# A change to a kernel

A Trainium2 kernel in raw Bass. Each change is traced through the code before it is run; then its result is given, and at the end why.

## The inputs

From the reference program:

~~~python
D_MODEL = 1024
BATCH = 1
SEQ = 256
DEPTH = 1
DEC_BATCH = 8
DEC_SEQ = 8
PAST_LEN = 1024
PAGE_SIZE = 128
HEAD_DIM = 64
N_FOX_HEADS = 8
N_MOBA_HEADS = 8
FOX_WIDTH = N_FOX_HEADS * HEAD_DIM
MOBA_WIDTH = N_MOBA_HEADS * HEAD_DIM
IN_WIDTH = 3 * FOX_WIDTH + N_FOX_HEADS + 3 * MOBA_WIDTH
FOX_QBLOCK = 128
MOBA_BLOCK = 256
MOBA_TOPK = 3
MOBA_QCHUNK = 16
T5_BUCKETS = 32
T5_MAX_DIST = 128
N_GROUPS = 4
EXPERTS_PER_GROUP = 8
N_EXPERTS = N_GROUPS * EXPERTS_PER_GROUP
TOPK_IN_GROUP = 2
D_EXPERT = D_MODEL // 4
MOE_ROW_BLOCK = 128
RMS_EPS = 1e-6
kernel_name = 'hymba_fox_moba_hmoe_decode_step'
~~~

The reference program's inputs, by name, type and shape:

~~~text
x_prompt: float32 [1, 256, 1024]
x_sample: float32 [8, 8, 1024]
cache_fox_k: float32 [1, 80, 128, 8, 64]
cache_fox_v: float32 [1, 80, 128, 8, 64]
cache_fox_logf: float32 [1, 80, 128, 8]
cache_moba_k: float32 [1, 80, 128, 8, 64]
cache_moba_v: float32 [1, 80, 128, 8, 64]
page_table: int32 [8, 8]
c_prompt: float32 [1, 1024]
c_sample: float32 [8, 1024]
w_ada: float32 [1, 1024, 6144]
b_ada: float32 [1, 6144]
g_attn: float32 [1, 1024]
w_in: float32 [1, 1024, 3080]
b_forget: float32 [1, 8]
g_out_fox: float32 [1, 512]
g_out_moba: float32 [1, 512]
t5_bias: float32 [32, 8]
w_out: float32 [1, 1024, 1024]
g_ffn: float32 [1, 1024]
w_router_group: float32 [1, 1024, 4]
b_router_group: float32 [1, 4]
w_router_expert: float32 [1, 1024, 32]
b_router_expert: float32 [1, 32]
w1: float32 [1, 32, 1024, 256]
w3: float32 [1, 32, 1024, 256]
w2: float32 [1, 32, 256, 1024]
g_final: float32 [1024]
~~~

## The kernel

This version passes the check below. Parts that the changes do not touch are left out, as marked.

~~~python
from contextlib import ExitStack
import numpy as np
import concourse.bass as bass
from concourse import mybir
F32 = mybir.dt.float32
I32 = mybir.dt.int32
U32 = mybir.dt.uint32
ALU = mybir.AluOpType
ACT = mybir.ActivationFunctionType
AX = mybir.AxisListType
P = 128
D = 1024
KC = D // P
NP = 256
NB = 8
NQ = 8
NS = NB * NQ
NT = NP + NS
TILES = [(0, P), (P, P), (2 * P, NS)]
H = 8
HD = 64
W = H * HD
PC = W // P
PAGES = 8
# ... lines 25 to 30 left out
DE = 256
FC = DE // P
BLK = 64
# ... lines 34 to 36 left out
BUCKETS = 32
# ... lines 38 to 74 left out
def make_distance_onehot():
    dist = np.concatenate([REV - 1 - np.arange(REV), np.arange(FWD)])
    half = BUCKETS // 2
# ... lines 78 to 84 left out
def trunk_kernel(nc, ins, outs):
# ... lines 86 to 89 left out
    n_phys = cache_fox_k.shape[1]
    cache_k, cache_v = [cache_fox_k, cache_moba_k], [cache_fox_v, cache_moba_v]
# ... lines 92 to 94 left out
    with ExitStack() as ctx:
        def sb(name, shape, dt=F32):
            return ctx.enter_context(nc.sbuf_tensor(name, shape, dt))
        def sem(name):
            return ctx.enter_context(nc.semaphore(name))
        RS = 3
        SLOT = 8 * D
# ... lines 102 to 104 left out
        slot = [ring[:, i * SLOT:(i + 1) * SLOT] for i in range(RS)]
# ... lines 106 to 114 left out
        oT = hT
        cst = sb("cst", [P, NCONST])
        def const(name, rows=P):
            a, b = CONST[name]
            return cst[0:rows, a:b] if a < NCONST else early[0:rows, a - NCONST:b - NCONST]
        ident, ones = const("ident"), const("ones")
# ... lines 121 to 127 left out
        t5_far = sb("t5_far", [P, H])
        rstd = sb("rstd", [P, NT])
        lfT = sb("lfT", [H, NT])
        lft = sb("lft", [P, 3, H])
        table = sb("table", [1, NB * PAGES], I32)
        def region(a, n):
            return work[:, a:a + n]
# ... lines 135 to 141 stand in the diff
        pr_pt = region(13056, 2 * 384).rearrange("p (a n) -> p a n", a=2)
        moba_tab = region(14336, H * NP).rearrange("p (h t) -> p h t", h=H)
        s_tile = region(14336, 512)
        p_tile = region(14912, 2 * 576).rearrange("p (a n) -> p a n", a=2)
        q_cur = region(16384, 2 * 512).rearrange("p (g c n) -> p g c n", g=2, c=16)
        fox_tab0 = region(16384, H * P).rearrange("p (h t) -> p h t", h=H)
        logf_raw = region(16384, 512)
        logf_tb = region(16896, 512)
        suffix = region(17408, 512)
        far_tab = region(17920, 512)
        own = region(18432, 1024).rearrange("p (g h t) -> p g h t", g=2, h=H)
        x_tok = region(10240, 3 * D).rearrange("p (t d) -> p t d", t=3)
# ... lines 154 to 171 left out
        y_a = region(0, 3 * D).rearrange("p (t d) -> p t d", t=3)
        y_b = region(3 * D, 2 * D + D // 2)
        y_b3 = [region(3072, D), region(4096, D), region(17408, D)]
        small = sb("small", [P, 640])
        silu_cT = small[:, 560:560 + KC * NSEQ].rearrange("p (k s) -> p k s", k=KC)
        gt_sum = small[:, 0:128]
        eq4 = small[:, 128:384]
        mx_a = region(16064, 256)
        mx_b = sb("mx_b", [P, P])
        mx_col = sb("mx_col", [64, 1])
        mx_diag = work[0:64, 14848:14912]
        drop = small[:, 384:448]
# ... lines 184 to 189 stand in the diff
        rt = sb("rt", [P, 280])
        g8 = rt[:, 0:24].rearrange("p (t n) -> p t n", t=3)
        gm8 = rt[:, 24:48].rearrange("p (t n) -> p t n", t=3)
        e8 = rt[:, 48:72].rearrange("p (t n) -> p t n", t=3)
        em8 = rt[:, 72:96].rearrange("p (t n) -> p t n", t=3)
        gidf = rt[:, 96:120].rearrange("p (t n) -> p t n", t=3)
        eidf = rt[:, 120:144].rearrange("p (t n) -> p t n", t=3)
# ... lines 197 to 225 left out
        mr = [rstd[:], region(16896, NT)]
        e_sig = work[0:BLK, 17408:17408 + 2 * DE].rearrange("p (a n) -> p a n", a=2)
        hid = region(17408 + 2 * DE, 2 * DE).rearrange("p (a n) -> p a n", a=2)
        hid_t = region(18752, 2 * FC * BLK).rearrange("p (a f t) -> p a f t", a=2, f=FC)
        ov_st = rt[0:1, 252:253]
        start_i = sb("start_i", [1, NE], I32)
        ov_i = sb("ov_i", [1, 2 * MAXOV], I32)
        nov_i = sb("nov_i", [1, 1], I32)
# ... lines 234 to 239 stand in the diff
        table_in, cst_in, c_in, par_in, x_in, small_in = [sem(n) for n in (
            "table_in", "cst_in", "c_in", "par_in", "x_in", "small_in")]
        names = """c_exp c_silu ada_half ada_mm ada_row mod_tp head_tp head_ev x_tp x_ev_a x_ev_v sq_done ssq_done
# ... lines 243 to 254 stand in the diff
            def __init__(self, c, turn=None):
                self.c, self.turn = c, turn
                self.u = c if turn is None else turn * 6 + c
                self.b = c // 2 if turn is None else turn * 3 + c // 2
                self.g = self.par = c % 2
                self.slot = c % RS
            def step(self, n):
                return Unit(self.c + n, self.turn)
            def count(self, fox, moba):
                v = (self.c // 2) * (fox + moba) + (self.c % 2) * fox
                return v if self.turn is None else self.turn * 3 * (fox + moba) + v
            def times(self, n, more=0):
                return self.u * n + more
            def in_slot(self, more):
                n = self.c // RS + more
                return n if self.turn is None else self.turn * 2 + n
        NU = 2 * NB
# ... lines 272 to 274 left out
        def proj_evac(r):
# ... lines 276 to 278 left out
            g, t = d
            n = TILES[t][1]
            return v_tok[0:n, g, t, :], ps[r % 4][0:n, :], 1.0
        def tok_evac(r):
            t, hf = r % 6 // 2, r % 2
            n = TILES[t][1]
            return (x_tok2, h_tok)[r // 6][0:n, t, 512 * hf:512 * hf + 512], ps[4 + r % 4][0:n, :]
# ... lines 286 to 294 stand in the diff
        @block.sync
        def _(sp):
            sp.dma_start(c_row[0:1, :], c_prompt).then_inc(c_in, 16)
            sp.dma_start(c_row[1:NSEQ, :], c_sample).then_inc(c_in, 16)
            sp.dma_start(cst[:], consts[:, 0:NCONST]).then_inc(cst_in, 16)
            ada = w_ada[0].rearrange("(k p) e -> p k e", p=P)
            win = w_in[0].rearrange("(k p) e -> p k e", p=P)
            for n in range(9):
                if n >= RS:
                    sp.wait_ge(ring_free[n % RS], n // RS)
                sv = slot[n % RS].rearrange("p (k e) -> p k e", k=KC)
                if n in WIN_AT:
                    at = 0
                    for c0, w in WIN_AT[n]:
                        sp.dma_start(sv[:, :, at:at + w], win[:, :, c0:c0 + w]).then_inc(ring_in[n % RS], 16)
                        at += w
                elif n == 0:
                    sp.dma_start(sv[:, :, 0:512], ada[:, :, 0:512]).then_inc(S["ada_half"], 16)
                    sp.dma_start(sv[:, :, 512:], ada[:, :, 512:D]).then_inc(ring_in[0], 16)
                else:
# ... lines 315 to 337 stand in the diff
            def load_expert(e, k, s, inc):
                sp.dma_start(w13_of[k][:, :, 0:DE], w1[0, e].rearrange("(k p) n -> p k n", p=P)).then_inc(inc, 16)
                sp.dma_start(w13_of[k][:, :, DE:], w3[0, e].rearrange("(k p) n -> p k n", p=P)).then_inc(inc, 16)
                sp.dma_start(w2_of[k], w2[0, e].rearrange("(k p) n -> p k n", p=P)).then_inc(inc, 16)
            for e, need in ((0, [(0, 9)]), (1, [(2, 8)]), (2, [(0, 9), (1, 9)]), (3, [(1, 9), (2, 8)])):
                for s, n in need:
                    sp.wait_ge(ring_free[s], n)
                load_expert(e, e, None, exp_in[e])
            def expert_at(w, e, pat):
                return w[0, bass.ds(e, 1)].rearrange(pat, p=P)
            def load_expert_dyn(e, k, inc):
                sp.dma_start(w13_of[k][:, :, 0:DE], expert_at(w1, e, "o (k p) n -> p (o k) n")).then_inc(inc, 16)
                sp.dma_start(w13_of[k][:, :, DE:], expert_at(w3, e, "o (k p) n -> p (o k) n")).then_inc(inc, 16)
                sp.dma_start(w2_of[k], expert_at(w2, e, "o (k p) n -> p (o k) n")).then_inc(inc, 16)
            with sp.Fori(0, NE // ES - 1) as turn:
                for k in range(ES):
                    sp.wait_ge(exp_free[k], turn + 1)
                    load_expert_dyn(turn * ES + ES + k, k, exp_in[k])
            sp.wait_ge(S["tabs"], 1)
            nov = sp.value_load(nov_i[0:1, 0:1], min_val=0, max_val=MAXOV)
            with sp.If(nov > 0):
                with sp.Fori(0, nov) as i:
                    e = sp.value_load(ov_i[0:1, bass.ds(i + MAXOV, 1)], min_val=0, max_val=NE - 1)
                    sp.wait_ge(exp_free[0], i + NE // ES)
                    load_expert_dyn(e, 0, S["ov_in"])
            sp.wait_ge(S["out_dma"], 16 * 14)
            sp.wait_ge(S["fin_out"], 16 * 3)
        @block.gpsimd
        def _(pool):
            pool.dma_start(table[:], page_table.rearrange("(o b) p -> o (b p)", o=1)).then_inc(table_in, 16)
# ... lines 368 to 379 left out
            nc.gpsimd.memset(zeros, 0.0).then_inc(S["zero_set"], 1)
            pool.wait_ge(S["zero_set"], 1)
            pool.dma_start(scr_y[NE * BLK:, :].rearrange("(j p) d -> p j d", p=BLK),
                           zeros.unsqueeze(1).broadcast_to([BLK, MAXOV, D])).then_inc(S["zero_dma"], 16)
# ... lines 384 to 396 left out
            nc.gpsimd.memset(q_cur, 0.0).then_inc(S["qcur_init"], 1)
            pool.wait_ge(S["qcur_init"], 1)
            pool.wait_ge(S["qrep_a"], 1)
            qr = q_rep.rearrange("p g b h e i -> p g b (h e) i")
            def unit_query(u):
                if u.c >= 2:
                    pool.wait_ge(S["scores"], u.times(1, -1))
# ... lines 404 to 407 left out
                last.then_inc(S["qcur"], 1)
# ... lines 409 to 415 left out
            pool.wait_ge(S["wo_done"], 1)
            nc.gpsimd.iota(iota_s, pattern=[[1, ASSIGN]], base=0, channel_multiplier=0,
                           allow_small_or_imprecise_dtypes=True).then_inc(S["iota_done"], 1)
# ... lines 419 to 426 left out
                nc.gpsimd.tensor_copy(h_cur[:, par], h_sort[:, :, bass.ds(r, BLK)]).then_inc(S["hx"], 1)
# ... lines 428 to 438 left out
                    nc.gpsimd.tensor_copy(h_cur[:, 0], h_sort[:, :, bass.ds(r, BLK)]).then_inc(S["ov_hx"], 1)
# ... lines 440 to 448 left out
        def _(act):
            at = 0
# ... lines 451 to 471 left out
            for k in range(0, KC, 2):
                act.wait_ge(S["x_tp"], k + 1)
                nc.scalar.copy(xT[:, k, :], ps[k % 4][:, 0:NT]).then_inc(S["x_ev_a"], 1)
# ... lines 475 to 479 left out
            def ada_evac(r):
                act.wait_ge(*ada_full(r))
                nc.scalar.copy(ada_row[r // 4 > 0][:, r % 2, :], ps[6 + r % 2][0:NSEQ, :]).then_inc(S["ada_row"], 1)
# ... lines 483 to 506 left out
            for g, (kp, ks_, vp, vs) in enumerate(((o_fk_p, o_fk_s, o_fv_p, o_fv_s),
# ... lines 508 to 510 left out
                for t in range(2):
                    act.dma_start(vpv[:, t, :], v_tok[:, g, t, :]).then_inc(S["out_dma"], 16)
# ... lines 513 to 522 left out
            act.dma_start(o_fl_s[0].rearrange("b i h -> (b i) h"), lft[0:NS, 2, :]).then_inc(S["out_dma"], 16)
            act.wait_ge(S["f_ready"], 2)
            act.dma_start(scr_f, work[0:H, 15500:15500 + NP]).then_inc(S["f_dma"], 16)
# ... lines 526 to 542 left out
            for b in range(NB):
                act.dma_start(own[NQ * b:NQ * b + NQ, 1, :, NQ * b:NQ * b + NQ],
                              shifted(384 + NQ, NQ, NQ)
                              ).then_inc(S["own_dma"], 16)
            for r in range(8, 12):
                ada_evac(r)
            for n in range(16):
                act.wait_ge(S["pr_max"], 3 * (n + 1))
                for j in range(2):
                    a, b = (0, P) if j == 0 else (P, 3 * P)
                    last = nc.scalar.activation(pr_s[:, n % 2, a:b], pr_s[:, n % 2, a:b], ACT.Exp,
                                                bias=pr_m[:, n % 2, j:j + 1], accum_out=pr_l[:, n % 2, j:j + 1])
# ... lines 555 to 570 stand in the diff
                nc.scalar.activation(sq[:, k, :], oT[:, k, :], ACT.Square).then_inc(S["osq"], 1)
            for g in range(2):
                act.wait_ge(S["var_done"], 2 + g)
                nc.scalar.activation(mr[g], mr[g], ACT.Sqrt).then_inc(S["sqrt_done"], 1)
            for k in range(KC):
                act.wait_ge(S["wo_done"], k + 1)
                nc.scalar.activation(sq[:, k, :], xT[:, k, :], ACT.Square).then_inc(S["sq2"], 1)
            act.wait_ge(S["var_done"], 4)
            nc.scalar.activation(rstd[:], rstd[:], ACT.Sqrt).then_inc(S["sqrt_done"], 1)
            act.dma_start(seq_oh, seq_onehot).then_inc(S["seq_in"], 16)
            act.wait_ge(S["lg_ready"], 1)
            nc.scalar.activation(gex, gex, ACT.Exp).then_inc(S["r_a"], 1)
            act.wait_ge(S["lg_ready"], 2)
            nc.scalar.activation(tex, tex, ACT.Exp).then_inc(S["r_a"], 1)
            for r in range(0, 12, 2):
                act.wait_ge(S["htok_tp"], r + 1)
                dst, src = tok_evac(r)
                nc.scalar.copy(dst, src).then_inc(S["htok_ev"], 1)
            for k in range(KC):
                act.wait_ge(S["sort_mm"], k + 1)
                nc.scalar.copy(h_sort[:, k, 0:512], ps[2 * (k % 2)][:, 0:512]).then_inc(S["sort_a"], 1)
            for r in range(6):
                act.wait_ge(S["gt_mm"], r + 1)
                t, hf = r // 2, r % 2
                n = TILES[t][1]
                nc.scalar.copy(g_tok[0:n, t, 512 * hf:512 * hf + 512], ps[4 + r % 2][0:n, :]).then_inc(S["gt_ev"], 1)
            act.wait_ge(S["onehot"], 6)
            act.wait_ge(S["sort_mm"], KC)
            act.dma_start(gfin, g_final.rearrange("(o d) -> o d", o=1).partition_broadcast(P)
                          .rearrange("p o n -> p (o n)")).then_inc(S["gf_in"], 16)
            def block_exp(e, par, hidden_full, done):
                act.wait_ge(hidden_full, e + 1)
                nc.scalar.activation(e_sig[:, par, :], ps[par][0:BLK, 0:DE], ACT.Exp, scale=-1.0).then_inc(done, 1)
            def block_turned(e, par):
                act.wait_ge(S["hid_tp"], e + 1)
                nc.scalar.copy(hid_t[:, par, :, :], ps[6][:, 0:FC * P].rearrange("p (f t) -> p f t", f=FC)[:, :, 0:BLK]
                               ).then_inc(S["hid_t"], 1)
            def block_y_act(e, par, before):
                act.wait_ge(S["y_mm"], e + 1)
                if before is not None:
                    act.wait_ge(S[f"y_dma{par}"], before * 16)
                nc.scalar.copy(y_st[0:BLK, par, 0:512], ps[2 + 2 * par][0:BLK, :]).then_inc(S["y_ev_a"], 1)
            def store_block(e, par):
                act.wait_ge(S["y_ev_a"], e + 1)
                act.wait_ge(S["y_ev_v"], e + 1)
                act.dma_start(scr_y[bass.ds(e * BLK, BLK), :], y_st[0:BLK, par, :]).then_inc(S[f"y_dma{par}"], 16)
# ... lines 617 to 633 left out
            with act.If(nov > 0):
                with act.Fori(0, nov) as i:
                    block_exp(i, 0, S["ov_h"], S["ov_exp"])
                    block_turned(i + NE, 0)
                    act.wait_ge(S["y_dma0"], i * 16 + 16 * (NE // 2))
                    act.wait_ge(S["ov_y"], i + 1)
                    nc.scalar.copy(y_st[0:BLK, 0, 0:512], ps[2][0:BLK, :]).then_inc(S["y_ev_a"], 1)
                    store_block(i + NE, 0)
            for t, (_, n) in enumerate(TILES):
                act.wait_ge(S["fin_sq"], 2 * t + 2)
                nc.scalar.activation(ss_f[0:n, t:t + 1], ss_f[0:n, t:t + 1], ACT.Sqrt).then_inc(S["fin_sqrt"], 1)
            act.wait_ge(S["fin_v"], 2)
            act.dma_start(y_prompt[0].rearrange("(t p) d -> p t d", p=P)[:, 0], x_tok2[:, 0, :]
                          ).then_inc(S["fin_out"], 16)
            act.wait_ge(S["fin_v"], 4)
            act.dma_start(y_prompt[0].rearrange("(t p) d -> p t d", p=P)[:, 1], x_tok2[:, 1, :]
                          ).then_inc(S["fin_out"], 16)
            act.wait_ge(S["fin_v"], 6)
            act.dma_start(y_sample.rearrange("b i d -> (b i) d"), x_tok2[0:NS, 2, :]).then_inc(S["fin_out"], 16)
        @block.vector
        def _(v):
# ... lines 655 to 682 left out
            def modulate(x, m_scale, m_shift, signal):
                sv = x[:, :, NP:].rearrange("p k (b i) -> p k b i", b=NB)
# ... lines 685 to 724 left out
            nc.vector.tensor_tensor_scan(f_cum[:, 0:P], const("ones", H), lfT[:, 0:P], 0.0, ALU.mult, ALU.add
                                         ).then_inc(S["f_ready"], 1)
            v.wait_ge(S["f_ready"], 1)
            nc.vector.tensor_tensor_scan(f_cum[:, P:NP], const("ones", H), lfT[:, P:NP], f_cum[:, P - 1:P],
                                         ALU.mult, ALU.add).then_inc(S["f_ready"], 1)
# ... lines 730 to 733 left out
            nc.vector.tensor_copy(bias_rows[:, 384 + NQ:], ps[5][0:H, REV:REV + FWD]).then_inc(S["t5_ev"], 1)
# ... lines 735 to 738 left out
            nc.vector.tensor_copy(lft[0:NS, 2, :], ps[6][0:NS, 2 * H:3 * H]).then_inc(S["lf_ev"], 1)
            v.wait_ge(S["zero_dma"], 16)
# ... lines 741 to 748 left out
            v.wait_ge(S["logf_in"], 16 * NB * PAGES)
# ... lines 750 to 799 left out
            def prompt_norm(n):
                v.wait_ge(S["pr_exp"], 2 * n + 2)
                link(nc.vector.reciprocal(pr_l[:, n % 2, :], pr_l[:, n % 2, :]))
# ... lines 803 to 805 left out
            def prompt_out(n):
                v.wait_ge(S["pr_pv"], n + 1)
                rows = slice(64 * (n % 2), 64 * (n % 2) + 64)
                nc.vector.tensor_copy(oT[rows, n // 2, 0:NP], ps[4 + n % 2][rows, 0:NP]).then_inc(S["pr_out"], 1)
            for n in range(16 + 2):
                if n < 16:
                    prompt_max(n)
                if 1 <= n < 17:
# ... lines 814 to 836 stand in the diff
                    nc.vector.tensor_reduce(gt_sum.rearrange("p (c i) -> p c i", c=16),
                                            bank[:, :].rearrange("p (c t i) -> p c i t", c=16, t=4),
                                            AX.X, ALU.add).then_inc(S["gt_ready"], 1)
                    tt(s_tile, bank[:, :], far_tab, ALU.add).then_inc(S["s_added"], 1)
                else:
                    d = suffix.rearrange("p (b c) -> p b c", b=NB)[:, bass.ds(u.b, 1), :] \
# ... lines 843 to 852 stand in the diff
                    g4 = ps[2][:, 0:256].rearrange("p (n c) -> p n c", n=4)
                    e4 = eq4.rearrange("p (n c) -> p n c", n=4)
                    ulink(nc.vector.tensor_reduce(drop, ps[2][:, 0:256].rearrange("p (n c) -> p c n", n=4), AX.X,
                                                  ALU.min))
                    ulink(tt(e4, g4, drop.unsqueeze(1).broadcast_to([P, 4, 64]), ALU.is_le))
                    ulink(tt(e4, e4, const("block_no").unsqueeze(2).broadcast_to([P, 4, 64]), ALU.mult))
                    ulink(nc.vector.tensor_reduce(drop, eq4.rearrange("p (n c) -> p c n", n=4), AX.X, ALU.max))
                    for q in range(2):
                        ulink(ts(pen[:, q, :], drop, const("block_id")[:, q:q + 1], NEG, ALU.is_equal, ALU.mult))
                    for q in range(2):
# ... lines 863 to 914 stand in the diff
                for c in range(PC):
                    k = g * PC + c
                    stt(oT[:, k, :], oT[:, k, :], parT[:, 64 + k:65 + k], mr[g], ALU.mult, ALU.mult
                        ).then_inc(S["on_done"], 1)
            gate = modT[:, MOD_GATE1 * KC:(MOD_GATE1 + 1) * KC, :]
            so = region(17408, NS)
            for k in range(KC):
                v.wait_ge(S["wo_mm"], k + 1)
                bank = ps[2 + k % 4]
                link(tt(so.rearrange("p (b i) -> p b i", b=NB), bank[:, NP:NT].rearrange("p (b i) -> p b i", b=NB),
                        gate[:, k, 1:].unsqueeze(2).broadcast_to([P, NB, NQ]), ALU.mult))
                link(tt(xT[:, k, NP:], xT[:, k, NP:], so, ALU.add))
                stt(xT[:, k, 0:NP], bank[:, 0:NP], gate[:, k, 0:1], xT[:, k, 0:NP], ALU.mult, ALU.add
                    ).then_inc(S["wo_done"], 1)
            v.wait_ge(S["ssq2"], 1)
# ... lines 930 to 932 left out
            v.wait_ge(S["r_mm"], 1)
# ... lines 934 to 944 left out
            tt(gex, lg[:, :, 0:NG], gm8[:, :, 0:1].broadcast_to([P, 3, NG]), ALU.subtract).then_inc(S["lg_ready"], 1)
# ... lines 946 to 956 left out
            tt(tex.unsqueeze(2), em8[:, :, 1:2], em8[:, :, 0:1], ALU.subtract).then_inc(S["lg_ready"], 1)
# ... lines 958 to 963 left out
            tt(Asum, A[:, 0], A[:, 1], ALU.add).then_inc(S["sel_rdy"], 1)
            v.wait_ge(S["r_a"], 2)
# ... lines 966 to 970 left out
            for r in range(1, 12, 2):
                v.wait_ge(S["htok_tp"], r + 1)
                dst, src = tok_evac(r)
                nc.vector.tensor_copy(dst, src).then_inc(S["v_moe"], 1)
            link(nc.vector.memset(ones32, 1.0))
            v.wait_ge(S["rank_mm"], 1)
# ... lines 977 to 1014 left out
            nc.vector.tensor_copy(nov_i[:], ov_hi[:, NE - 1:NE]).then_inc(S["tabs"], 1)
# ... lines 1016 to 1030 left out
            nc.vector.tensor_copy(g2_row[:, 512:], ps[7][0:NSEQ, :]).then_inc(S["g2_ev"], 1)
# ... lines 1032 to 1044 left out
                nc.vector.tensor_copy(y_st[0:BLK, par, 512:], ps[3 + 2 * par][0:BLK, :]).then_inc(S["y_ev_v"], 1)
# ... lines 1046 to 1062 left out
                    nc.vector.tensor_copy(y_st[0:BLK, 0, 512:], ps[3][0:BLK, :]).then_inc(S["y_ev_v"], 1)
# ... lines 1064 to 1082 left out
        def _(pe):
            mm, tp = nc.tensor.matmul, nc.tensor.transpose
# ... lines 1085 to 1141 left out
            for r, (transposed, item, col, d) in enumerate(PROJ):
# ... lines 1143 to 1147 left out
                for k in range(KC):
# ... lines 1149 to 1155 left out
                    if r in (8, 15) and k == 0:
                        last.then_inc(ring_free[(item - 1) % RS], 1)
                last.then_inc(S["proj_mm"], 1)
            pe.wait_ge(S["f_ready"], 2)
            for t, (t0, n) in enumerate(TILES):
                last = tp(ps[6][0:n, t * H:(t + 1) * H], lfT[:, t0:t0 + n], const("ident", H)[:, 0:H])
                if t == 0:
                    last.then_inc(ring_free[4 % RS], 1)
# ... lines 1164 to 1179 left out
            for g in range(2):
                for h in range(H):
                    rows = slice(64 * (h % 2), 64 * (h % 2) + 64)
# ... lines 1183 to 1188 left out
            later = small[:, 128:256].rearrange("p (c h) -> p c h", c=16)
            bank = ps[5][:, :].rearrange("p (c t h) -> p c t h", c=16, t=4)
# ... lines 1191 to 1202 left out
            def prompt_scores(n):
                rows, c = head_rows(n)
# ... lines 1205 to 1210 left out
                mm(ps[n % 2][:, P:3 * P], q[:, P:NP], k[:, 0:NP], start=True, stop=True).then_inc(S["pr_smm"], 1)
# ... lines 1212 to 1218 left out
            def prompt_pv(n):
                rows, _ = head_rows(n)
# ... lines 1221 to 1227 left out
                cols = slice(n % H * HD, (n % H + 1) * HD)
                o = ps[4 + n % 2]
                mm(o[rows, 0:P], v_tok[:, n // H, 0, cols], pr_pt[:, n % 2, 0:P], start=True, stop=True)
                mm(o[rows, P:NP], v_tok[:, n // H, 0, cols], pr_pt[:, n % 2, P:NP], start=True, stop=False)
                mm(o[rows, P:NP], v_tok[:, n // H, 1, cols], pr_pt[:, n % 2, NP:3 * P], start=False, stop=True
                   ).then_inc(S["pr_pv"], 1)
            for n in range(16 + 2):
                if n < 16:
                    prompt_scores(n)
                if 1 <= n < 17:
# ... lines 1238 to 1255 stand in the diff
                mm(ps[2][:, P:2 * P], const("half1"), gt_sum, start=True, stop=True).then_inc(S["gate_mm"], 1)
            def unit_max(u):
                pe.wait_ge(S["max_part"], u.times(1, 1))
                tp(ps[3][:, 0:P], mx_b[:], ident).then_inc(S["max_t"], 1)
            def unit_bcast(u):
                pe.wait_ge(S["diag"], u.times(1, 1))
# ... lines 1262 to 1313 stand in the diff
                    pe.wait_ge(S["wo_done"], m - 3)
                for k in range(KC):
                    last = mm(ps[2 + m % 4][:, 0:NT], wv[:, k, m * P:(m + 1) * P], oT[:, k, :],
                              start=(k == 0), stop=(k == KC - 1))
                last.then_inc(S["wo_mm"], 1)
            sum_squares(0, sq, range(KC), S["sq2"], 0, S["ssq2"], ring_free[1])
            pe.wait_ge(S["h2_done"], KC)
            for t, (t0, n) in enumerate(TILES):
                for k in range(KC):
                    last = mm(ps[1][0:n, 36 * t:36 * t + 36], hT[:, k, t0:t0 + n], wr[:, k, :],
                              start=(k == 0), stop=(k == KC - 1))
            last.then_inc(S["r_mm"], 1)
            for r in range(12):
# ... lines 1327 to 1329 left out
                if r == 0:
                    pe.wait_ge(S["wo_done"], KC)
                if r >= 4:
                    pe.wait_ge(S["htok_ev" if r % 2 == 0 else "v_moe"], (r - 4) // 2 + 1)
                for c in range(4):
                    last = tp(ps[4 + r % 4][0:n, c * P:(c + 1) * P], src[:, 4 * hf + c, t0:t0 + n], ident)
                last.then_inc(S["htok_tp"], 1)
            pe.wait_ge(S["sel_rdy"], 1)
# ... lines 1338 to 1343 left out
            last.then_inc(S["rank_mm"], 1)
            pe.wait_ge(S["tabs"], 1)
            pe.wait_ge(S["htok_ev"], 6)
            pe.wait_ge(S["v_moe"], 6)
            for k in range(KC):
                if k >= 2:
                    pe.wait_ge(S["sort_a"], k - 1)
                    pe.wait_ge(S["sort_v"], k - 1)
                for lo, hi, bank in ((0, 512, 2 * (k % 2)), (512, ASSIGN, 2 * (k % 2) + 1)):
                    for t, (_, n) in enumerate(TILES):
                        if k == 0 and lo == 0:
                            pe.wait_ge(S["onehot"], 2 * t + 2)
                        last = mm(ps[bank][:, 0:hi - lo], h_tok[0:n, t, k * P:(k + 1) * P], place1[0:n, t, lo:hi],
                                  start=(t == 0), stop=(t == 2))
                last.then_inc(S["sort_mm"], 1)
# ... lines 1359 to 1361 left out
            last.then_inc(S["g2_tp"], 1)
            pe.wait_ge(S["g2_ev"], 1)
            pe.wait_ge(S["seq_in"], 16)
            for r in range(6):
                t, hf = r // 2, r % 2
                t0, n = TILES[t]
                if r >= 2:
                    pe.wait_ge(S["gt_ev"], r - 1)
                mm(ps[4 + r % 2][0:n, :], seq_oh[:, t0:t0 + n], g2_row[:, 512 * hf:512 * hf + 512],
                   start=True, stop=True).then_inc(S["gt_mm"], 1)
            pe.wait_ge(S["gt_ev"], 6)
# ... lines 1373 to 1377 left out
            def block_turn(par):
                for f in range(FC):
                    last = tp(ps[6][:, f * P:(f + 1) * P], hid[:, par, f * P:(f + 1) * P], ident)
                last.then_inc(S["hid_tp"], 1)
# ... lines 1382 to 1389 left out
            def step_hidden(e, k, turn):
                pe.wait_ge(exp_in[k], turn * 48 + 48)
                pe.wait_ge(S["hx"], e + 1)
# ... lines 1393 to 1452 left out
~~~

## The check

Each version is built for the chip and then run in the instruction-level simulator with its race detector on. The run must end, and the outputs must be finite and agree with the reference within bounds. A version can fail by a data race, a semaphore race, a deadlock, NaN or inf, wrong values, a read of memory that it has not written, or a refusal by the build. The simulator fills memory that was never written with NaN and refuses most reads of bytes that still belong to an earlier tile.

## Change 1, to the kernel above

~~~diff
--- before.py
+++ after.py
@@ -135,7 +135,9 @@
         qkT = region(0, 16 * NT).rearrange("p (c t) -> p c t", c=16)
         v_tok = region(5120, 6 * W).rearrange("p (g t n) -> p g t n", g=2, t=3)
         q_rep = region(8192, 2 * D).rearrange("p (g b h e i) -> p g b h e i", g=2, b=NB, h=H, e=2)
-        kt = region(10240, 4096).rearrange("p (q n) -> p q n", q=2)
+        kt = [region(at, 4096).rearrange("p (q n) -> p q n", q=2) for at in (10240, 1024)]
+        s_nat = region(0, 512)
+        o_nat = region(512, P)
         k_out = region(10240, 6 * W).rearrange("p (g t n) -> p g t n", g=2, t=3)
         fox_tab = region(10240, H * NP).rearrange("p (h t) -> p h t", h=H)
         pr_s = region(12288, 2 * 384).rearrange("p (a n) -> p a n", a=2)
@@ -184,6 +186,7 @@
         pen = small[:, 448:576].rearrange("p (q n) -> p q n", q=2)
         rsum = small[:, 576:640]
         p_half = sb("p_half", [P, 256])
+        l_part = p_half[:, 0:128].rearrange("p (a n) -> p a n", a=2)
         pr_m = sb("pr_m", [P, 2, 2])
         pr_l = sb("pr_l", [P, 2, 2])
         lg = small[:, 0:108].rearrange("p (t n) -> p t n", t=3)
@@ -234,6 +237,7 @@
         assert MAXOV == 9
         ps = [ctx.enter_context(nc.psum_tensor(f"ps{i}", [P, 512], F32)) for i in range(8)]
         ring_in = [sem(f"ring_in{i}") for i in range(RS)]
+        pages_v_in = [sem(f"pages_v_in{i}") for i in range(RS)]
         ring_free = [sem(f"ring_free{i}") for i in range(RS)]
         exp_in = [sem(f"exp_in{i}") for i in range(ES)]
         exp_free = [sem(f"exp_free{i}") for i in range(ES)]
@@ -243,12 +247,12 @@
             var_done sqrt_done mod_ev h_done fg_mm fg_v fg_a proj_mm proj_a proj_v ktok_tp ktok_ev out_dma
             lf_tp lf_ev f_ready f_dma t5_mm t5_ev w_dma tab_dma own_init own_dma own_mm own_done logf_in
             logf_pre suf_mm suf_done pr_smm pr_max pr_exp pr_norm pr_tp pr_pt pr_pv pr_out qrep_a qrep_p
-            qcur_init qcur scores kt_ready s_added gt_ready gate_mm max_part max_t diag max_bc p_sub p_exp
-            p_add lsum pv o_done vl vlc vlp hx osq ossq on_done wo_mm wo_done sq2 ssq2 h2_done r_mm
-            lg_ready sel_rdy rank_mm tabs onehot iota_done htok_tp htok_ev g2_tp g2_ev gt_mm gt_ev sort_mm
-            sort_a sort_v h_mm h_exp hid hid_tp hid_t y_mm y_ev_a y_ev_v y_dma0 y_dma1 v_moe ov_in ov_hx
-            ov_h ov_exp ov_hid ov_y gather_a gather_b gf_in zero_set zero_dma fin_sq fin_sqrt fin_v fin_out
-            seq_in pad_done r_a""".split()
+            qcur_init qcur scores kt_ready s_added s_copied s_turned o_copied o_turned o_init gt_ready
+            gate_mm max_part max_t diag max_bc p_sub p_exp p_add lsum pv o_done vl vlc vlp hx osq ossq
+            on_done wo_mm wo_done sq2 ssq2 h2_done r_mm lg_ready sel_rdy rank_mm tabs onehot iota_done
+            htok_tp htok_ev g2_tp g2_ev gt_mm gt_ev sort_mm sort_a sort_v h_mm h_exp hid hid_tp hid_t y_mm
+            y_ev_a y_ev_v y_dma0 y_dma1 v_moe ov_in ov_hx ov_h ov_exp ov_hid ov_y gather_a gather_b gf_in
+            zero_set zero_dma fin_sq fin_sqrt fin_v fin_out seq_in pad_done r_a""".split()
         S = {n: sem(n) for n in names}
         block = ctx.enter_context(nc.Block())
         class Unit:
@@ -286,9 +290,9 @@
         ADA_AT = [0, 1, 5, 6, 7, 8]
         WIN_AT = {2: [(0, 1024)], 3: [(1024, 512), (1544, 512)], 4: [(2056, 1024)]}
         WLOADS = [4, 3, 3]
-        def unit_loads(u):
-            n = 16 * (WLOADS[u.slot] + 2 * PAGES * (u.c // RS + 1))
-            return n if u.turn is None else u.turn * (2 * 16 * 2 * PAGES) + n
+        def key_loads(u):
+            n = 16 * (WLOADS[u.slot] + PAGES * (u.c // RS + 1))
+            return n if u.turn is None else u.turn * (2 * 16 * PAGES) + n
         def ada_full(r):
             n = ADA_AT[r // 2]
             return (S["ada_mm"], r // 2 + 1) if r % 2 == 0 else (ring_free[n % RS], n // RS + 1)
@@ -315,23 +319,39 @@
                     m = ADA_AT.index(n)
                     sp.dma_start(sv, ada[:, :, m * D:(m + 1) * D]).then_inc(ring_in[n % RS], 16)
             sp.wait_ge(table_in, 16)
-            def load_unit(u):
+            def pages(u):
+                for a in range(PAGES):
+                    yield a, sp.value_load(table[0:1, bass.ds(u.b * PAGES + a, 1)], min_val=0, max_val=n_phys - 1)
+            def load_keys(u, first):
                 kd = slot[u.slot][:, 0:4096].rearrange("p (a n) -> p a n", a=PAGES)
+                for a, page in pages(u):
+                    if a == 0:
+                        if first:
+                            sp.wait_ge(ring_free[u.slot], 3)
+                        else:
+                            sp.wait_ge(S["kt_ready"], u.times(2, -4))
+                    sp.dma_start(kd[:, a, :], cache_k[u.g][0, bass.ds(page, 1)].rearrange("r t h d -> (r t) (h d)")
+                                 ).then_inc(ring_in[u.slot], 16)
+            def load_values(u):
                 vd = slot[u.slot][:, 4096:].rearrange("p (q t n) -> p q t n", q=2, t=4)
-                for a in range(PAGES):
-                    r = sp.value_load(table[0:1, bass.ds(u.b * PAGES + a, 1)], min_val=0, max_val=n_phys - 1)
+                for a, page in pages(u):
                     if a == 0:
                         sp.wait_ge(ring_free[u.slot], u.in_slot(3))
-                    sp.dma_start(kd[:, a, :], cache_k[u.g][0, bass.ds(r, 1)].rearrange("r t h d -> (r t) (h d)")
-                                 ).then_inc(ring_in[u.slot], 16)
                     sp.dma_start(vd[32 * (a % 4):32 * (a % 4) + 32, a // 4, :, :],
-                                 cache_v[u.g][0, bass.ds(r, 1)].rearrange("r (t l) h d -> (r l) t (h d)", t=4)
-                                 ).then_inc(ring_in[u.slot], 16)
+                                 cache_v[u.g][0, bass.ds(page, 1)].rearrange("r (t l) h d -> (r l) t (h d)", t=4)
+                                 ).then_inc(pages_v_in[u.slot], 16)
+            load_keys(Unit(0), True)
+            for c in range(2):
+                load_keys(Unit(c + 1), True)
+                load_values(Unit(c))
             with sp.Fori(0, 2) as turn:
                 for j in range(6):
-                    load_unit(Unit(j, turn))
-            for c in range(12, NU):
-                load_unit(Unit(c))
+                    u = Unit(2 + j, turn)
+                    load_keys(u.step(1), False)
+                    load_values(u)
+            load_keys(Unit(15), False)
+            load_values(Unit(14))
+            load_values(Unit(15))
             sp.wait_ge(ring_free[1], 8)
             sp.dma_start(slot[1].rearrange("p (k e) -> p k e", k=KC),
                          w_out[0].rearrange("(k p) e -> p k e", p=P)).then_inc(ring_in[1], 16)
@@ -555,16 +575,33 @@
                     last.then_inc(S["pr_exp"], 1)
                 act.wait_ge(S["pr_tp"], n + 1)
                 nc.scalar.copy(pr_pt[:, n % 2, :], ps[2 + n % 2][:, 0:384]).then_inc(S["pr_pt"], 1)
+            def copy_scores(u):
+                act.wait_ge(S["scores"], u.times(1, 1))
+                nc.scalar.copy(s_nat, ps[0][:, :]).then_inc(S["s_copied"], 1)
             def unit_exp(u):
                 act.wait_ge(S["p_sub"], u.times(3, 3))
                 nc.scalar.activation(p_tile[:, u.par, :], p_tile[:, u.par, :], ACT.Exp).then_inc(S["p_exp"], 1)
+            def copy_output(u):
+                act.wait_ge(S["pv"], u.times(1, 1))
+                nc.scalar.copy(o_nat, ps[6][:, 0:P]).then_inc(S["o_copied"], 1)
+            copy_scores(Unit(0))
             for c in range(2):
+                copy_scores(Unit(c + 1))
                 unit_exp(Unit(c))
+                if c:
+                    copy_output(Unit(0))
             with act.Fori(0, 2) as turn:
                 for j in range(6):
-                    unit_exp(Unit(2 + j, turn))
+                    u = Unit(2 + j, turn)
+                    copy_scores(u.step(1))
+                    unit_exp(u)
+                    copy_output(u.step(-1))
             for c in range(14, NU):
+                if c + 1 < NU:
+                    copy_scores(Unit(c + 1))
                 unit_exp(Unit(c))
+                copy_output(Unit(c - 1))
+            copy_output(Unit(NU - 1))
             act.wait_ge(S["o_done"], 2 * NU)
             act.wait_ge(S["pr_out"], 16)
             for k in range(KC):
@@ -814,23 +851,25 @@
                     prompt_norm(n - 1)
                 if n >= 2:
                     prompt_out(n - 2)
-            LINKS = (3, 11)
+            LINKS = (2, 10)
             sv = s_tile.rearrange("p (q h t i) -> p q h t i", q=2, h=H, t=4)
             def transpose_keys(u, q):
                 if q == 0:
-                    v.wait_ge(ring_in[u.slot], unit_loads(u))
-                nc.vector.transpose(kt[:, q, :].rearrange("p (c a l) -> p a c l", c=16, a=4),
+                    v.wait_ge(ring_in[u.slot], key_loads(u))
+                    if u.c >= 2:
+                        v.wait_ge(S["scores"], u.times(1, -1))
+                nc.vector.transpose(kt[u.par][:, q, :].rearrange("p (c a l) -> p a c l", c=16, a=4),
                                     slot[u.slot][:, 2048 * q:2048 * q + 2048]
                                     .rearrange("p (a c l) -> p a c l", c=16, a=4)).then_inc(S["kt_ready"], 1)
-            def unit_scores(u, nxt, prev):
+            def unit_softmax(u, later, old):
                 moba = u.g == 1
                 did = [0]
                 def ulink(ins):
                     did[0] += 1
                     ins.then_inc(S["vlc"], 1)
                     v.wait_ge(S["vlc"], u.count(*LINKS) + did[0])
-                bank = ps[u.par]
-                v.wait_ge(S["scores"], u.times(1, 1))
+                bank = ps[1]
+                v.wait_ge(S["s_turned"], u.times(1, 1))
                 if u.c >= 1:
                     v.wait_ge(S["p_sub"], u.times(3))
                 if moba:
@@ -843,10 +882,8 @@
                         .rearrange("p o c -> p (o c)").unsqueeze(2).broadcast_to([P, 64, NQ])
                     tt(s_tile.rearrange("p (c i) -> p c i", c=64), bank[:, :].rearrange("p (c i) -> p c i", c=64),
                        d, ALU.add).then_inc(S["s_added"], 1)
-                if prev is not None:
-                    prev_add(prev)
-                if nxt is not None:
-                    transpose_keys(nxt, 0)
+                if moba and later is not None:
+                    transpose_keys(later, 0)
                 v.wait_ge(S["s_added"], u.times(1, 1))
                 if moba:
                     v.wait_ge(S["gate_mm"], u.count(0, 1) + 1)
@@ -863,52 +900,57 @@
                         ulink(tt(sv[:, q], sv[:, q], pen[:, q, :].rearrange("p (h i) -> p h i", h=H).unsqueeze(2)
                                  .broadcast_to([P, H, 4, NQ]), ALU.add))
                 own_u = own[:, u.g, :, bass.ds(u.b * NQ, NQ)]
-                ulink(tt(mx_a, s_tile[:, 0:256], s_tile[:, 256:512], ALU.max))
-                ulink(nc.vector.tensor_reduce(mx_b[:, 0:64].rearrange("p (h i) -> p h i", h=H),
-                                              mx_a.rearrange("p (h t i) -> p h i t", h=H, t=4), AX.X, ALU.max))
                 mb = mx_b[:, 0:64].rearrange("p (h i) -> p h i", h=H)
+                ulink(nc.vector.tensor_reduce(mb, s_tile.rearrange("p (q h t i) -> p h i q t", q=2, h=H, t=4),
+                                              AX.XY, ALU.max))
                 tt(mb, mb, own_u, ALU.max).then_inc(S["max_part"], 1)
-                if nxt is not None:
-                    transpose_keys(nxt, 1)
+                if later is not None:
+                    if not moba:
+                        transpose_keys(later, 0)
+                    transpose_keys(later, 1)
                 v.wait_ge(S["max_t"], u.times(1, 1))
                 ulink(nc.vector.reduce_max(mx_col[:], ps[3][0:64, 0:P], AX.X))
                 assert did[0] == LINKS[u.g]
                 ts(mx_diag[:], const("ident", 64)[:, 0:64], mx_col[:, 0:1], None, ALU.mult).then_inc(S["diag"], 1)
-                if prev is not None:
-                    prev_out(prev)
+                if old is not None:
+                    unit_output(old)
                 v.wait_ge(S["max_bc"], u.times(1, 1))
                 m = ps[4][:, 0:64].rearrange("p (h i) -> p h i", h=H)
                 pt = p_tile[:, u.par, :]
                 for q in range(2):
-                    tt(pt[:, 256 * q:256 * q + 256].rearrange("p (h t i) -> p h t i", h=H, t=4), sv[:, q],
+                    tt(pt[:, 256 * q:256 * q + 256].rearrange("p (t h i) -> p h t i", h=H, t=4), sv[:, q],
                        m.unsqueeze(2).broadcast_to([P, H, 4, NQ]), ALU.subtract).then_inc(S["p_sub"], 1)
                 tt(pt[:, 512:576].rearrange("p (h i) -> p h i", h=H), own_u, m, ALU.subtract).then_inc(S["p_sub"], 1)
-            def prev_add(u):
                 v.wait_ge(S["p_exp"], u.times(1, 1))
-                tt(p_half[:], p_tile[:, u.par, 0:256], p_tile[:, u.par, 256:512], ALU.add).then_inc(S["p_add"], 1)
-            def prev_out(u):
+                nc.vector.tensor_reduce(l_part[:, u.par, :], pt.rearrange("p (s n) -> p n s", s=9), AX.X, ALU.add
+                                        ).then_inc(S["p_add"], 1)
+            def unit_output(u):
                 v.wait_ge(S["lsum"], u.times(1, 1))
-                nc.vector.reciprocal(rsum, ps[5][:, 64 * u.par:64 * u.par + 64]).then_inc(S["vlp"], 1)
+                nc.vector.reciprocal(rsum, ps[5][:, 0:64]).then_inc(S["vlp"], 1)
                 v.wait_ge(S["vlp"], u.times(1, 1))
-                v.wait_ge(S["pv"], u.times(1, 1))
+                v.wait_ge(S["o_turned"], u.times(1, 1))
+                o = ps[5][:, P:2 * P].rearrange("p (c r i) -> p c r i", c=4, r=4)
                 for r in range(2):
                     rows = slice(64 * r, 64 * r + 64)
-                    tt(oT[rows, 4 * u.g:4 * u.g + 4, bass.ds(u.b * NQ + NP, NQ)],
-                       ps[6 + u.par][rows, 0:64].rearrange("p (c r i) -> p c r i", c=4, r=2)[:, :, r, :],
+                    tt(oT[rows, 4 * u.g:4 * u.g + 4, bass.ds(u.b * NQ + NP, NQ)], o[rows, :, r, :],
                        rsum[rows, :].rearrange("p (c r i) -> p c r i", c=4, r=2)[:, :, r, :], ALU.mult
                        ).then_inc(S["o_done"], 1)
-            transpose_keys(Unit(0), 0)
-            transpose_keys(Unit(0), 1)
+            nc.vector.memset(ps[6][:, 0:P], 0.0).then_inc(S["o_init"], 1)
+            v.wait_ge(S["pr_pv"], 16)
+            v.wait_ge(S["qcur"], 1)
             for c in range(2):
-                unit_scores(Unit(c), Unit(c + 1), Unit(c - 1) if c else None)
+                for q in range(2):
+                    transpose_keys(Unit(c), q)
+            for c in range(2):
+                unit_softmax(Unit(c), Unit(c + 2), None)
             with v.Fori(0, 2) as turn:
                 for j in range(6):
                     u = Unit(2 + j, turn)
-                    unit_scores(u, u.step(1), u.step(-1))
-            unit_scores(Unit(14), Unit(15), Unit(13))
-            unit_scores(Unit(15), None, Unit(14))
-            prev_add(Unit(15))
-            prev_out(Unit(15))
+                    unit_softmax(u, u.step(2), u.step(-2))
+            for c in range(14, NU):
+                unit_softmax(Unit(c), None, Unit(c - 2))
+            for c in range(14, NU):
+                unit_output(Unit(c))
             for g in range(2):
                 v.wait_ge(S["ossq"], g + 1)
                 inv_rms(mr[g], ps[g][:, 0:NT], W)
@@ -1238,18 +1280,28 @@
                     prompt_transpose(n - 1)
                 if n >= 2:
                     prompt_pv(n - 2)
-            def unit_scores(u):
-                pe.wait_ge(S["qcur"], u.times(1, 1))
-                if u.c >= 2:
-                    pe.wait_ge(S["s_added"], u.times(1, -1))
-                ktv = kt.rearrange("p q (c n) -> p q c n", c=16)
-                for q in range(2):
-                    pe.wait_ge(S["kt_ready"], u.times(2, q + 1))
-                    for h in range(H):
-                        for e in range(2):
-                            last = mm(ps[u.par][:, (q * H + h) * 32:(q * H + h + 1) * 32], ktv[:, q, 2 * h + e, :],
-                                      q_cur[:, u.g, 2 * h + e, :], start=(e == 0), stop=(e == 1))
-                last.then_inc(S["scores"], 1)
+            def unit_scores(u, quarter):
+                if quarter == 0:
+                    pe.wait_ge(S["qcur"], u.times(1, 1))
+                    pe.wait_ge(S["kt_ready"], u.times(2, 2))
+                ktv = kt[u.par].rearrange("p q (c n) -> p q c n", c=16)
+                for h in (2 * quarter, 2 * quarter + 1):
+                    rows = slice(32 * (h % 4), 32 * (h % 4) + 32)
+                    o = ps[0][rows, h // 4 * 256:h // 4 * 256 + 256].rearrange("p (q n) -> p q n", q=2)
+                    for e in range(2):
+                        last = mm(o, q_cur[:, u.g, 2 * h + e, :], ktv[:, :, 2 * h + e, :], start=(e == 0),
+                                  stop=(e == 1))
+                if quarter == 3:
+                    last.then_inc(S["scores"], 1)
+            def turn_scores(u):
+                pe.wait_ge(S["s_copied"], u.times(1, 1))
+                if u.c >= 1:
+                    pe.wait_ge(S["s_added"], u.times(1))
+                for half in range(2):
+                    for q in range(2):
+                        at = (q * 2 + half) * P
+                        last = tp(ps[1][:, at:at + P], s_nat[:, (half * 2 + q) * P:(half * 2 + q + 1) * P], ident)
+                last.then_inc(S["s_turned"], 1)
             def unit_gate(u):
                 pe.wait_ge(S["gt_ready"], u.count(0, 1) + 1)
                 mm(ps[2][:, 0:P], const("half0"), gt_sum, start=True, stop=True)
@@ -1262,52 +1314,71 @@
                 mm(ps[4][:, 0:64], const("ones", 64), mx_diag[:], start=True, stop=True).then_inc(S["max_bc"], 1)
             def unit_sum(u):
                 pe.wait_ge(S["p_add"], u.times(1, 1))
-                o = ps[5][:, 64 * u.par:64 * u.par + 64]
-                ph = p_half[:].rearrange("p (h t i) -> p h t i", h=H, t=4)
-                for t in range(4):
-                    mm(o.rearrange("p (h i) -> p h i", h=H), ones, ph[:, :, t, :], start=(t == 0), stop=False)
-                mm(o, ones, p_tile[:, u.par, 512:576], start=False, stop=True).then_inc(S["lsum"], 1)
-            def unit_pv(u):
-                pe.wait_ge(S["p_exp"], u.times(1, 1))
-                if u.c >= 2:
-                    pe.wait_ge(S["o_done"], u.times(2, -2))
+                if u.c >= 1:
+                    pe.wait_ge(S["o_done"], u.times(2))
+                mm(ps[5][:, 0:64], ones, l_part[:, u.par, :], start=True, stop=True).then_inc(S["lsum"], 1)
+            def unit_pv(u, c):
+                if c == 0:
+                    pe.wait_ge(S["p_exp"], u.times(1, 1))
+                    pe.wait_ge(pages_v_in[u.slot], u.in_slot(1) * (16 * PAGES))
+                    if u.c >= 1:
+                        pe.wait_ge(S["o_copied"], u.times(1))
                 vv = slot[u.slot][:, 4096:].rearrange("p (g n) -> p g n", g=8)
-                pt = p_tile[:, u.par, 0:512].rearrange("p (q h t i) -> p q h t i", q=2, h=H, t=4)
-                for c in range(PC):
-                    o = ps[6 + u.par][:, 16 * c:16 * c + 16]
-                    for j in range(8):
-                        last = mm(o.rearrange("p (h i) -> p h i", h=2), vv[:, j, c * P:(c + 1) * P],
-                                  pt[:, j // 4, 2 * c:2 * c + 2, j % 4, :], start=(j == 0), stop=False)
-                    if c == PC - 1:
-                        last.then_inc(ring_free[u.slot], 1)
-                    last = mm(o, v_tok[0:NS, u.g, 2, c * P:(c + 1) * P], p_tile[0:NS, u.par, 512 + 16 * c:528 + 16 * c],
-                              start=False, stop=True)
-                last.then_inc(S["pv"], 1)
-            def unit_step(u, prev):
-                unit_scores(u)
+                o = ps[6][32 * c:32 * c + 16, 0:P]
+                for j in range(8):
+                    last = mm(o, p_tile[:, u.par, 64 * j + 16 * c:64 * j + 16 * c + 16], vv[:, j, c * P:(c + 1) * P],
+                              start=(j == 0), stop=False)
+                if c == PC - 1:
+                    last.then_inc(ring_free[u.slot], 1)
+                last = mm(o, p_tile[0:NS, u.par, 512 + 16 * c:528 + 16 * c], v_tok[0:NS, u.g, 2, c * P:(c + 1) * P],
+                          start=False, stop=True)
+                if c == PC - 1:
+                    last.then_inc(S["pv"], 1)
+            def turn_output(u):
+                pe.wait_ge(S["o_copied"], u.times(1, 1))
+                tp(ps[5][:, P:2 * P], o_nat, ident).then_inc(S["o_turned"], 1)
+            def unit_step(u, nxt, prev, old):
+                turn_scores(u)
+                if nxt is not None:
+                    unit_scores(nxt, 0)
+                if old is not None:
+                    turn_output(old)
                 if u.g == 1:
                     unit_gate(u)
+                if nxt is not None:
+                    unit_scores(nxt, 1)
+                    unit_scores(nxt, 2)
+                unit_max(u)
+                if nxt is not None:
+                    unit_scores(nxt, 3)
                 if prev is not None:
-                    unit_pv(prev)
-                unit_max(u)
+                    unit_pv(prev, 0)
+                unit_bcast(u)
                 if prev is not None:
+                    for c in range(1, PC):
+                        unit_pv(prev, c)
                     unit_sum(prev)
-                unit_bcast(u)
             pe.wait_ge(S["pr_out"], 16)
+            pe.wait_ge(S["o_init"], 1)
+            for quarter in range(4):
+                unit_scores(Unit(0), quarter)
             for c in range(2):
-                unit_step(Unit(c), Unit(c - 1) if c else None)
+                unit_step(Unit(c), Unit(c + 1), Unit(c - 1) if c else None, None)
             with pe.Fori(0, 2) as turn:
                 for j in range(6):
                     u = Unit(2 + j, turn)
-                    unit_step(u, u.step(-1))
+                    unit_step(u, u.step(1), u.step(-1), u.step(-2))
             for c in range(14, NU):
-                unit_step(Unit(c), Unit(c - 1))
-            unit_pv(Unit(NU - 1))
-            unit_sum(Unit(NU - 1))
+                unit_step(Unit(c), Unit(c + 1) if c + 1 < NU else None, Unit(c - 1), Unit(c - 2))
+            turn_output(Unit(14))
+            for c in range(PC):
+                unit_pv(Unit(15), c)
+            unit_sum(Unit(15))
+            turn_output(Unit(15))
             for g in range(2):
                 sum_squares(g, sq, range(g * PC, (g + 1) * PC), S["osq"], 0, S["ossq"])
             pe.wait_ge(S["on_done"], KC)
-            pe.wait_ge(ring_in[1], 16 * (WLOADS[1] + 2 * PAGES * 5 + 1))
+            pe.wait_ge(ring_in[1], 16 * (WLOADS[1] + PAGES * 5 + 1))
             wv = slot[1].rearrange("p (k e) -> p k e", k=KC)
             for m in range(KC):
                 if m >= 4:
~~~

### Trace

1. Hunks in diff order.
- Layout: `kt` becomes two buffers (work 10240..14336 and 1024..5120); `s_nat` 0..512 and `o_nat` 512..640 are new; `l_part` lies in `p_half[:,0:128]`.
- Semaphores: `pages_v_in[3]`, s_copied, s_turned, o_copied, o_turned, o_init; `unit_loads` becomes `key_loads`.
- SP: keys and values load separately.
- ACT: `copy_scores` (ps[0] to s_nat) and `copy_output` (ps[6] to o_nat).
- DVE: keys are transposed two units ahead; `unit_softmax` and `unit_output`; memset of ps[6].
- PE: scores go to ps[0] with operands swapped, are turned into ps[1]; pv goes to ps[6] and is turned into ps[5][:,128:256]; the sum goes to ps[5][:,0:64].

2. Do the new buffers overlap live data? `qkT` is 16*320 = 5120 words from 0, under kt[1], s_nat and o_nat. DVE waits `v.wait_ge(S["pr_pv"], 16)`, behind every prompt score on PE, and `S["qcur"]` at 1, which Pool gives after `pool.wait_ge(S["qrep_a"], 1)`. The q_rep lines are left out; the printed waits cover the shown readers. ACT's s_nat copy needs scores 1, hence kt_ready 2, hence those waits.

3. Loads. For u=0, `key_loads` is 16*(4+8) = 192 on ring_in[0], right with only keys counted. Keys of u=3 wait kt_ready 2*3-4 = 2, both transposes of unit 0. Values of u=3 wait ring_free[0] at 4, pv of unit 0. The turn-1 case c=7 (u=13) waits ring_free[1] at 2+2+3 = 7, the end of pv 10. pages_v_in at u=13 is (2+2+1)*128 = 640, five loads of slot 1. The final ring_in[1] count is 16*(3+40+1), five units plus w_out. These agree.

4. Score shapes. `q_cur[:, u.g, 2*h+e, :]` is [128,32] and `ktv[:, :, 2*h+e, :]` is [128,2,128]; the output is 32 rows at 32*(h%4) and 256 columns. Heads h and h+4 share a quadrant and bank, but the first group has stopped before the second starts, so clearing bits costs no data. The turn takes source (half*2+q)*128 to (q*2+half)*128, which gives column 256q+32h, the old layout. Start partition 96 is among the tile positions that the Trainium skill's TensorE page lists.

5. Output shapes. p_tile is now (t h i), so column 64j+16c is j=4q+t, heads 2c and 2c+1. The product is 16 rows at 32c. ACT copies all 128 rows of ps[6]; rows 16..31 of each quadrant come from `nc.vector.memset(ps[6][:, 0:P], 0.0)`, and PE waits o_init. After the turn, column 32c+8r+i with rows 64r picks each head's own dims. The nine 64-wide slices sum in `l_part`. LINKS count: fox 2; moba 4+2+2+2 = 10. All agree.

6. Buffer reuse. kt[u.par] for u waits scores u-1, which is unit u-2 finished. ps[0] is overwritten only after turn_scores waits s_copied u+1. s_nat is rewritten after scores u+2, issued behind turn_scores(u) on PE, where matmuls complete in order. ps[1] waits s_added u. p_tile and l_part of u-2 are released by `unit_output(old)` (o_turned, lsum) before DVE writes them for u. ps[6] is guarded by o_copied u. Closed.

7. Deadlock? Unit 2: turn_scores(2) needs s_copied 3, whose scores come from step 1. turn_output(0) needs o_copied 1; ACT reaches it after exp(1), which needs p_sub 6, behind max_bc 2 from step 1. unit_bcast(2) needs only diag; DVE then takes unit_output(0) with lsum 1 and o_turned 1 already given. unit_sum(1) waits o_done 2, given there. exp(2) follows copy_scores(3), whose scores 4 come in step 2 before pv(1). At the end, unit_sum(15) waits o_done 30, given by unit_output(14). No cycle.

8. ps[5] holds two things: the sums (columns 0..63) and the turned output (128..255). Can PE write one half while DVE reads the other? In the loop, turn_output(u-2) is issued before unit_max(u), and DVE reaches unit_output(u-2) only after `v.wait_ge(S["max_t"], u.times(1, 1))`. That orders the transpose before the reciprocal. unit_sum(u-1) waits o_done 2(u-1), so reads of unit u-2 are over. Steps 2 to 15 close this way.

9. The epilogue has no later unit_max. PE: `unit_sum(Unit(15))` then `turn_output(Unit(15))`, which waits only `o_copied` 16, given by ACT after pv(15). DVE: unit_output(15) waits lsum 16, then `nc.vector.reciprocal(rsum, ps[5][:, 0:64])`; the o_turned wait stands after the reciprocal. When lsum 16 fires, DVE may read ps[5] while PE writes `ps[5][:, P:2*P]`. No printed wait of either engine orders these two.

10. Could timing or another semaphore hide it? pv(15) ends before unit_sum(15), which is held for o_done 30; ACT's o_copied 16 depends only on pv 16, so it can already be there and the transpose can follow the sum at once. Unit 14 has the same hole: turn_output(14) waits o_copied 15, and DVE's reciprocal waits lsum 15 alone. Columns differ, but the Trainium skill's PSUM page says a TensorE write and a VectorE read of one bank and quadrant collide even at disjoint columns, and asks for guarding by bank. Both touch all four quadrants of bank 5.

11. Old form, for comparison: the next ps[5] write waited p_add of the next unit, which DVE issued after prev_out, so every ps[5] write was ordered against reads, at the tail too. That order went with the removed block.

12. Weighing: layouts, counts and loop waits hold. The one fault found is the unordered ps[5] bank access at the tail (units 14 and 15), with unit 15 likely to overlap in time. Wrong bytes do not follow from disjoint columns, so the doubt is whether the detector judges by bank. The forecast is a PSUM bank conflict counted as a data race.

Verdict before the run: it fails with a data race (chance of passing: 36 in 100).

### Result

The version failed with a data race.

~~~text
PsumBankConflict: PSUM bank conflict (core 0): PE WRITE(ps5) and the earlier DVE READ(ps5) both use PSUM bank 5, partitions 0-31, and nothing orders them: the earlier instruction is DVE instruction #518 and engine PE is only synchronized with DVE instructions through #516.
Prior Instruction I-5024 : DVE Reciprocal wait:S[lsum]>=15 out=[dt.float32@small_set+576:[[640, 128], [1, 64]]] in=[dt.float32@ps5_set:[[512, 128], [1, 64]]]  update:S[vlp]++1
Current Instruction I-7066 :  PE Matmult wait:S[o_copied]>=15 out=[dt.float32@ps5_set+128:[[512, 128], [1, 128]]] in=[dt.float32@cst_set:[[943, 128], [1, 128]], dt.float32@work_set+512:[[19456, 128], [1, 128]]] start_tensor_calc=True stop_tensor_calc=True is_transpose=True tile_size=(128, 128) tile_position=(0, 0)  update:S[o_turned]++1
~~~

## Trying a fix

Steps 9 and 10 found it. The message shows unit 14: DVE #518, the Reciprocal behind `lsum>=15`, read bank 5 before PE's transpose I-7066, behind only `o_copied>=15`; PE knew DVE through #516. The read must wait for `o_turned` too.

~~~diff
--- before.py
+++ after.py
@@ -927,7 +927,7 @@
             def unit_output(u):
                 v.wait_ge(S["lsum"], u.times(1, 1))
+                v.wait_ge(S["o_turned"], u.times(1, 1))
                 nc.vector.reciprocal(rsum, ps[5][:, 0:64]).then_inc(S["vlp"], 1)
                 v.wait_ge(S["vlp"], u.times(1, 1))
-                v.wait_ge(S["o_turned"], u.times(1, 1))
                 o = ps[5][:, P:2 * P].rearrange("p (c r i) -> p c r i", c=4, r=4)
                 for r in range(2):
~~~

Both PE writes of a unit to bank 5 now precede both DVE reads, and `unit_sum(Unit(15))` waits `o_done` 30 before it writes again. No cycle arises: `turn_output(14)` needs `pv` 15 and ACT's copy, which stands behind exp(15) and so `p_sub` 48, given by DVE before `unit_output(14)`; and unit 15's turn needs `pv` 16. In the loop the turn already stands before `unit_max`. Counts and space are unchanged. What remains is a hidden second fault after unit 14 or wrong values, which this run did not reach. Chance of passing: 87 in 100.

The patched version passed the check.

The run confirms that waiting on `o_turned` before the reciprocal closes units 14 and 15, and that no second fault or wrong value stood behind them; the patched version was not run on a chip. It cures the fault. In the loop that order already held, so it gives up only the tail's overlap of reciprocal and transpose. The forecast's "both DVE reads" are three instructions: the reciprocal and two multiplies.

## Why change 1 failed

The deciding rule is the one on the Trainium skill's PSUM page: PSUM accesses by two engines are ordered by bank and quadrant, not by address. A chip would be at risk here although the columns are disjoint: a TensorE write with a VectorE read in one bank and quadrant raises `PSUM_COLLISION` and spoils reads, if they overlap in time.

Before the change, bank 5 held the sums alone in these steps, and the output stayed in `ps[6 + u.par]`, so no transpose could meet the reciprocal.

The trace in hindsight. The forecast was right. Steps 8 to 10 decided it: step 8 shows why the loop is safe, and step 10 names unit 14, the reported one. Step 12 expected an overlap most at unit 15, but the check stopped at unit 14. Its doubt, "whether the detector judges by bank", is settled: it does. Its clause "Wrong bytes do not follow from disjoint columns" is false for a chip: the PSUM page reports wrong data in colliding reads at disjoint columns too.

Step 11's account of the old form holds, the tail included. After unit 15 the next `ps[5]` writes there are the `wo_mm` products at m = 3 and 7, behind PE's wait on `on_done`, which DVE gives after `prev_out(Unit(15))`.

Step 2 leaned on left-out `q_rep` lines, and nothing in the runs speaks against it.

To carry over. When a change puts a second result into a PSUM bank that another engine reads, check each write to the bank against every read that touches the same quadrant of it, whatever the columns, also in the epilogue, where a wait the loop relied on may be missing.
